# A change to a kernel

A Trainium2 kernel in raw Bass. Each change is traced through the code before it is run; then its result is given, and at the end why.

## The inputs

From the reference program:

~~~python
D_MODEL = 1024
BATCH = 1
SEQ = 256
DEPTH = 2
GRID_W = 64
CTX_LEN = 256
HEAD_DIM = 64
ATTN_SCALE = HEAD_DIM ** -0.5
NA_HEADS = 8
NA_WIDTH = NA_HEADS * HEAD_DIM
WIN_ROWS = 8
WIN_COLS = 16
QCOL_BLK = 16
KCOL_BAND = QCOL_BLK + WIN_COLS
POOL_WINDOWS = (2, 4, 8, 16)
POOL_GROUPS = 4
POOL_GW = 128
POOL_WIDTH = POOL_GROUPS * POOL_GW
SWA_HEADS = 8
SWA_KV_HEADS = 2
SWA_GROUP = SWA_HEADS // SWA_KV_HEADS
SWA_WIDTH = SWA_HEADS * HEAD_DIM
SWA_KV_WIDTH = SWA_KV_HEADS * HEAD_DIM
SWA_WINDOW = 128
SWA_BLK = 128
ROPE_THETA = 10000.0
ROPE_AXIS_DIM = HEAD_DIM // 2
N_BRANCHES = 3
BRANCH_W = 512
IN_DIM = 3 * NA_WIDTH + POOL_WIDTH + SWA_WIDTH + 2 * SWA_KV_WIDTH + N_BRANCHES * D_MODEL
N_GROUPS = 4
EXP_PER_GROUP = 8
N_EXPERTS = N_GROUPS * EXP_PER_GROUP
TOP_K = 2
D_EXPERT = 512
MOE_BLK = 128
N_MOD = 6
NORM_EPS = 1e-6
NEG_INF = -1e30
kernel_name = 'hybrid_natten_pool_swa_hmoe_dit'
_drawn_inputs = setup_inputs
def setup_inputs(seed: int = 0) -> dict:
    key = jax.random.key(seed)
    ks = jax.random.split(key, 23)
    f32 = jnp.float32
    def nrm(k, shape, std):
        return jax.random.normal(k, shape, f32) * std
    D = D_MODEL
    return {
        'x': nrm(ks[0], (BATCH, SEQ, D), 1.0),
        'c': nrm(ks[1], (BATCH, D), 1.0),
        'ctx': nrm(ks[2], (BATCH, CTX_LEN, D), 1.0),
        'c_ctx': nrm(ks[3], (D,), 1.0),
        'w_mod': nrm(ks[4], (DEPTH, D, N_MOD * D), D ** -0.5),
        'b_mod': nrm(ks[5], (DEPTH, N_MOD * D), 0.02),
        'norm1_g': 1.0 + nrm(ks[6], (DEPTH, D), 0.02),
        'norm2_g': 1.0 + nrm(ks[7], (DEPTH, D), 0.02),
        'w_in': nrm(ks[8], (DEPTH, D, IN_DIM), D ** -0.5),
        'rpb_a': nrm(ks[9], (DEPTH, NA_HEADS, 2 * WIN_ROWS - 1, 2 * WIN_COLS - 1), 0.5),
        'w_pool': nrm(ks[10], (DEPTH, POOL_GROUPS, POOL_GW, POOL_GW), POOL_GW ** -0.5),
        'pool_scale': 1.0 + nrm(ks[11], (DEPTH, POOL_WIDTH), 0.1),
        'sink_c': nrm(ks[12], (DEPTH, SWA_HEADS), 1.0),
        'w_branch': nrm(ks[13], (DEPTH, N_BRANCHES, BRANCH_W, D), BRANCH_W ** -0.5),
        'w_out': nrm(ks[14], (DEPTH, D, D), D ** -0.5),
        'w_router_group': nrm(ks[15], (DEPTH, D, N_GROUPS), D ** -0.5),
        'b_router_group': nrm(ks[16], (DEPTH, N_GROUPS), 0.01),
        'w_router_expert': nrm(ks[17], (DEPTH, D, N_EXPERTS), D ** -0.5),
        'b_router_expert': nrm(ks[18], (DEPTH, N_EXPERTS), 0.01),
        'w_exp_gate': nrm(ks[19], (DEPTH, N_EXPERTS, D, D_EXPERT), D ** -0.5),
        'w_exp_up': nrm(ks[20], (DEPTH, N_EXPERTS, D, D_EXPERT), D ** -0.5),
        'w_exp_down': nrm(ks[21], (DEPTH, N_EXPERTS, D_EXPERT, D), D_EXPERT ** -0.5),
        'final_g': 1.0 + nrm(ks[22], (D,), 0.02),
    }
def setup_inputs(seed=0):
    import zlib
    import numpy as np
    out = dict(_drawn_inputs(seed))
    spreads = {}
    factors = {'sink_c': 8.0, 'b_router_expert': 4.341, 'final_g': 8.031, 'b_router_group': 2.904}
    for name, (base, spread) in spreads.items():
        noise = np.random.default_rng([zlib.crc32(name.encode()), seed]).standard_normal(out[name].shape)
        drawn = base * np.exp(spread * noise) if base else spread * noise
        out[name] = jnp.asarray(drawn.astype(out[name].dtype))
    for name, factor in factors.items():
        out[name] = (out[name] * factor).astype(out[name].dtype)
    return out
~~~

## The kernel

This version passes the check below. Parts that the changes do not touch are left out, as marked.

~~~python
from contextlib import ExitStack
import concourse.bass as bass
from concourse import mybir
F32 = mybir.dt.float32
F32R = mybir.dt.float32r
BF16 = mybir.dt.bfloat16
I32 = mybir.dt.int32
U32 = mybir.dt.uint32
ALU = mybir.AluOpType
ACT = mybir.ActivationFunctionType
AX = mybir.AxisListType.X
P = 128
D = 1024
KC = D // P
SEQ = 256
NTOK = 2 * SEQ
DEPTH = 2
HD = 64
SBUF_TOP = 229344
HEADS = 8
ROWS, GW = 4, 64
SCALE = HD ** -0.5
IN_TILES = 5888 // P
COLS = {"aq": 0, "ak": 4, "av": 8, "u": 12, "cq": 16, "ck": 20, "cv": 21, "g": 22}
N_MOD = 6
MB = 384
MOD_BLOCKS, MBC = N_MOD * D // MB, MB // P
FIRST_MODS = -(-2 * D // MB)
WEIGHT_SLOTS = 6
DMA_SCRATCH = 4096
EPS = 1e-6
NEG = -1e30
RPB_REPEATS = GW + 1
NG, EPG = 4, 8
NE = NG * EPG
FE = 512
BLK = 64
HALF = BLK // 2
MORE = 32
AHEAD = 3
LATENT, CONTEXT = slice(0, SEQ), slice(SEQ, NTOK)
CONST_COLS = {"ident": 128, "rot": 128, "mean": 128, "cos": 256, "sin": 256, "colok": 64, "colneg": 64,
# ... lines 43 to 47 left out
NCONST = _at
class Signal:
    def __init__(self, sem, counts):
        self.sem, self.counts, self.n, self.seen = sem, counts, 0, {}
    def tick(self, *step, by=1):
        self.n += by
        self.seen[step] = self.n
        return by
    def at(self, *step):
        return self.counts[step] if self.counts else 1
def mixer_jobs(l):
    both = l == 0
# ... lines 60 to 100 left out
def hybrid_block(nc, t, out, counts=None):
    signals = {}
    y_rows = nc.dram_tensor("y_rows", (3 * NTOK + BLK, D), F32).ap()
    ctx = ExitStack()
    with ctx:
        def sb(name, shape, dt=F32):
            return ctx.enter_context(nc.sbuf_tensor(name, shape, dt))
        def signal(name):
            s = Signal(ctx.enter_context(nc.semaphore(name)), counts and counts[name])
            signals[name] = s
            return s
        def placed(name, shape, at, dt=F32):
            return nc.alloc_sbuf_tensor_at(name, shape, dt, offset=at)
        MOE_AT = SBUF_TOP - 96 * 1024
        ARENA_AT = MOE_AT - 46 * 1024
        HT_AT = ARENA_AT - 4 * KC * NTOK
        WS_AT = HT_AT - WEIGHT_SLOTS * 4 * D
        xt = sb("xt", [P, KC, NTOK])
        ht = placed("ht", [P, KC, NTOK], HT_AT)
        arena = placed("arena", [P, 46 * 256], ARENA_AT)
        moe = placed("moe", [P, 96 * 256], MOE_AT)
        ws = placed("ws", [P, WEIGHT_SLOTS, 8, P], WS_AT)
        aux = sb("aux", [P, 4, 512])
        mrow = sb("mrow", [P, 512])
        ident, rot, mean_w = sb("ident", [P, P]), sb("rot", [P, P]), sb("mean_w", [P, P])
        cos, sin = sb("cos", [P, SEQ]), sb("sin", [P, SEQ])
        colok, colneg = sb("colok", [P, GW]), sb("colneg", [P, GW])
        edge = sb("edge", [P, 4, 16])
        small = sb("small", [P, 32])
        tri_b, ones_b = sb("tri_b", [P, P], BF16), sb("ones_b", [P, P], BF16)
        cond = sb("cond", [P, KC, 32])
        colv = sb("colv", [P, 144])
        modv = sb("modv", [P, DEPTH, 2, N_MOD * KC])
        gain = sb("gain", [P, 2, 2, KC])
        half_gate = sb("half_gate", [P, 2, KC])
        sink, minus_sink = sb("sink", [P, DEPTH, HEADS]), sb("minus_sink", [P, DEPTH, HEADS])
        wr = sb("wr", [P, KC, NG + NE])
        br = sb("br", [P, NG + NE])
        stat = sb("stat", [P, 2, 16])
        eps = sb("eps", [P, 1])
        route_w = sb("route_w", [P, 2, 4])
        dest = sb("dest", [P, 2, 4], U32)
        slots1 = sb("slots1", [P, NTOK])
        n_of = sb("n_of", [1, NE], I32)
        start_of = sb("start_of", [1, NE], I32)
        ps = ctx.enter_context(nc.psum_tensor("ps", [P, 8, 512], F32))
        def part(base, kib, size, *dims, dt=F32):
            v = base[:, int(kib * 256):int((kib + size) * 256)]
            if dt is not F32:
                v = v.bitcast(dt)
            if len(dims) == 2:
                v = v.rearrange("p (a b) -> p a b", b=dims[1])
            if len(dims) == 3:
                v = v.rearrange("p (a b c) -> p a b c", b=dims[1], c=dims[2])
            return v
# ... lines 156 to 170 left out
        ysb = [part(arena, 40 + 2 * i, 2) for i in range(3)]
        sq_tile = [part(arena, 32 + 4 * i, 4, KC, P) for i in range(2)]
        yg = [[part(arena, 16 + 8 * i + 4 * k, 4) for k in range(2)] for i in range(2)]
        act_g = [aux[:, i, 0:256] for i in range(3)]
# ... lines 175 to 197 left out
        ck_raw, rt0, rt1 = prob[0][:, 0, :], prob[0][:, 1, 0:SEQ], prob[0][:, 1, SEQ:]
        sq, rs = [aux[:, i, :] for i in range(3)], aux[:, 3, :]
        swa = aux[:, 3, :].rearrange("p (q k) -> p q k", q=2)
        aux_flat = aux[:, :, :].rearrange("p a b -> p (a b)")
        pad = [aux_flat[:, i * 544:(i + 1) * 544].rearrange("p (s n) -> p s n", s=2) for i in range(2)]
        bias = [aux[:, i, :].rearrange("p (q r k) -> p q r k", q=2, r=ROWS) for i in range(4)]
        tile_bank, score_bank = [ps[:, i, :] for i in range(2)], ps[:, 2:4, :]
        prob_bank = ps[:, 4:6, :].rearrange("p b (k q) -> p (b k) q", q=SEQ)
        pv_bank, misc = ps[:, 6, :], ps[:, 7, :]
# ... lines 207 to 227 left out
        def mod_place(i):
            return i if i < FIRST_MODS else i % 2
        def width(l):
            return NTOK if l == 0 else SEQ
        def streams(l):
            return [(0, LATENT), (1, CONTEXT)] if l == 0 else [(0, LATENT)]
        def kt_of(kind, h):
            return (ck[HD * (h % 2):HD * (h % 2) + HD, h // 4, :] if kind == "c"
                    else ak[HD * (h % 2):HD * (h % 2) + HD, h // 2, :])
        def q_of(kind):
            return cq if kind == "c" else aq
        def v_of(kind, h, tile):
            return (cv[:, tile, HD * (h // 4):HD * (h // 4) + HD] if kind == "c"
                    else av[:, tile, HD * h:HD * h + HD])
# ... lines 242 to 265 left out
        def plan_banks():
            order = [("in", c) for c in range(KC)]
            for l in range(DEPTH):
                for j in mixer_jobs(l):
                    if j[0] == "tile":
                        order.append((l,) + j[1:])
                    if j[0] == "pool":
                        order += [(l, "pool", gr) for gr in range(4)]
                order += [(l, "g2", n) for n in range(KC)] + [(l, "wo", n) for n in range(KC)]
            return {step: i % 2 for i, step in enumerate(order)}
# ... lines 276 to 285 left out
        def high_part(i):
            return w_first if i in firsts else w_hi[:, i % 2]
        def ws_release(l, job):
            if job[0] == "tile":
                return g["tile_done"], (l, job[1], job[2])
            if job[0] == "pool":
                return g["pool_done"], (l, 3)
            if job[0] == "g2":
                return g["gate_done"], (l, job[1])
            if job[0] == "wb" and job[1] == 0 and l == 0:
                return g["branches_ab"], (l, job[2])
            if job[0] == "wb":
                return g["branch_done"], (l, job[2])
            return g["out_done"], (l, job[1])
        block = ctx.enter_context(nc.Block())
        @block.sync
        def _(sp):
            def const(name, dst):
                a, b = CONST_AT[name]
                sp.dma_start(dst, t["consts"][:, a:b]).then_inc(g["consts_in"].sem, g["consts_in"].tick(name, by=16))
# ... lines 306 to 313 left out
            a, b = CONST_AT["mean"]
            sp.dma_start(mean_w[:, :], t["consts"][:, a:b]).then_inc(g["mean_in"].sem, g["mean_in"].tick(by=16))
            sp.dma_start(vec_rows[0:96, 0, :], t["b_mod"].rearrange("l (a p) -> (l a) p", p=P)) \
                .then_inc(g["vecs_in"].sem, g["vecs_in"].tick(0, by=16))
# ... lines 318 to 325 left out
            def load_mod(l, n):
                i = len(mods)
                mods.append((l, n))
                if i >= FIRST_MODS:
                    last = i - FIRST_MODS if i < FIRST_MODS + 2 else i - 2
                    sp.wait_ge(g["modp_done"].sem, g["modp_done"].at(*mods[last]))
                at = mod_place(i)
                sp.dma_start(mw[at], t["w_mod"][l, n]).then_inc(mw_in[at].sem, mw_in[at].tick(l, n, by=16))
            def load_expert(e_src, slot, pieces=range(6)):
                for i in pieces:
                    if i < 4:
                        ks = slice(2 * i, 2 * i + 2)
                        sp.dma_start(wgu[slot][:, ks], e_src(t["w_exp_gate_up"])[:, ks]) \
                            .then_inc(gu_in[slot].sem, 16)
                    else:
                        ks = slice(2 * (i - 4), 2 * (i - 4) + 2)
                        sp.dma_start(wd[slot][:, ks, :], e_src(t["w_exp_down"])[:, ks, :]) \
                            .then_inc(wd_in[slot].sem, 16)
            held = []
            def load_weight(l, src, m, job):
                slot = len(held) % WEIGHT_SLOTS
                if len(held) >= WEIGHT_SLOTS:
                    last, step = held[-WEIGHT_SLOTS]
                    sp.wait_ge(last.sem, last.at(*step))
                sp.dma_start(ws[:, slot, 0:m, :], src).then_inc(ws_in[slot].sem, ws_in[slot].tick(l, job, by=16))
                held.append(ws_release(l, job))
# ... lines 352 to 372 left out
                        def source(w):
                            return w[l, bass.ds(2 * i + slot, 1)].rearrange("a p k n -> (a p) k n")
# ... lines 375 to 378 left out
            sp.wait_ge(g["fin_copied"].sem, g["fin_copied"].at(1))
            sp.wait_ge(g["prep"].sem, g["prep"].at("fin", 1))
            sp.dma_start(out[0].rearrange("(t p) d -> p t d", p=P), hr[:, 0:2, :]) \
                .then_inc(g["out_saved"].sem, g["out_saved"].tick(0, by=16))
            sp.wait_ge(g["out_saved"].sem, 16)
        @block.tensor
        def _(pe):
            free = {}
            def claim(bank):
                if bank in free:
                    s, step = free.pop(bank)
                    pe.wait_ge(s.sem, s.at(*step))
            def next_tile_bank(*step):
                claim(tile_banks[step])
                return tile_banks[step]
            def product(l, job, bank, cols, hi, lo, ready=None, rows=range(KC), hi_at=0):
                slot, w = ws_slots[(l, job)], w_hi[:, split_at[(l, job)] % 2]
                pe.wait_ge(g["w_lo_set"].sem, g["w_lo_set"].at(l, job))
                for i, k in enumerate(rows):
                    if ready:
                        pe.wait_ge(g[ready].sem, g[ready].at(l, k))
                    a_hi, a_lo = hi[:, hi_at + i, 0:cols], lo[:, i, 0:cols]
                    pe.matmul(ps[:, bank, 0:cols], w[:, k, :], a_hi, start=(i == 0), stop=False)
                    pe.matmul(ps[:, bank, 0:cols], w[:, k, :], a_lo, start=False, stop=False)
                    mm = pe.matmul(ps[:, bank, 0:cols], w_lo[:, slot, k, :], a_hi, start=False, stop=(k == rows[-1]))
                return mm
# ... lines 405 to 417 left out
            def weights(l, job):
                slot = ws_slots[(l, job)]
                pe.wait_ge(ws_in[slot].sem, ws_in[slot].at(l, job))
                return ws[:, slot]
# ... lines 422 to 440 left out
            def modp(l, n):
                i = n_mod[0]
                n_mod[0] += 1
                bank, at = (2 + i % 2 if i < FIRST_MODS else 7), mod_place(i)
                claim(bank)
                pe.wait_ge(mw_in[at].sem, mw_in[at].at(l, n))
                for k in range(KC):
                    q = k % 4
                    mm = pe.matmul(ps[32 * q:32 * q + 32, bank, 0:MB], cond[:, k, :], mw[at][:, k, :], start=(k < 4), stop=(k >= 4))
                mm.then_inc(g["modp_done"].sem, g["modp_done"].tick(l, n))
                free[bank] = (g["modp_copied"], (l, n))
            def modt(l, n):
                first = l == 0 and n < FIRST_MODS
                bank, rows = (4 + n % 2, mrows[n % 2]) if first else (7, mrow)
                if first:
                    pe.wait_ge(g["modp_copied"].sem, g["modp_copied"].at(l, n))
                claim(bank)
                for q in range(MBC):
                    mm = pe.transpose(ps[:, bank, q * P:(q + 1) * P], rows[:, q * P:(q + 1) * P], ident[:, :])
                mm.then_inc(g["modt_done"].sem, g["modt_done"].tick(l, n))
                free[bank] = (g["mod_summed"], (l, n))
            def mean(l, which, c):
                w = width(l) if which != "n1" else NTOK
                if c == 0:
                    claim(6)
                pe.wait_ge(g["sq_done"].sem, g["sq_done"].at(l, which, c))
                pe.matmul(pv_bank[:, 0:w], mean_w[:, :], sq[c % 3][:, 0:w], start=(c == 0), stop=(c == KC - 1)) \
                    .then_inc(g["mean_done"].sem, g["mean_done"].tick(l, which, c))
                if c == KC - 1:
                    free[6] = (g["rstd_sqrt"], (l, which))
# ... lines 471 to 480 left out
            for l in range(DEPTH):
# ... lines 482 to 620 left out
                for k in range(KC):
                    pe.wait_ge(g["norm_add"].sem, g["norm_add"].at(l, "n2", k))
                    mm = pe.matmul(ps[0:NG + NE, 6, 0:w_all], wr[:, k, :], ht[:, k, 0:w_all], start=(k == 0), stop=(k == KC - 1))
                mm.then_inc(g["logits_t"].sem, g["logits_t"].tick(l))
# ... lines 625 to 649 left out
                def pick_x(picks, tiles):
                    for tile in tiles:
                        for j in range(2):
                            mm = pe.matmul(ps[BLK * j:BLK * j + BLK, 0, :], picks[:, tile, :], hr[:, tile, 512 * j:512 * j + 512],
                                           start=(tile == 0), stop=(tile == nt - 1))
                    if tile == nt - 1:
                        mm.then_inc(g["xs_done"].sem, 1)
                def turn_x():
                    for c in range(4):
                        mm = pe.transpose(ps[:, 7, c * P:(c + 1) * P], xs[:, c * P:(c + 1) * P], ident[:, :])
                    mm.then_inc(g["xt_done"].sem, 1)
                def gate_up(bank, x, w):
                    for k in range(KC):
                        for j in range(2):
                            at = P * (k % 4) + BLK * (k // 4)
                            mm = pe.matmul(ps[BLK * j:BLK * j + BLK, bank, :].rearrange("p (g n) -> p g n", g=2), x[:, at:at + BLK],
                                           w[:, k, 512 * j:512 * j + 512].rearrange("p (g n) -> p g n", g=2), start=(k == 0), stop=(k == KC - 1))
                    mm.then_inc(g["gu_done"].sem, 1)
                def turn_h(src):
                    for c in range(2):
                        mm = pe.transpose(ps[:, 1, c * P:(c + 1) * P], src[:, c * P:(c + 1) * P], ident[:, :])
                    mm.then_inc(g["hidt_done"].sem, 1)
                def down(bank, src, w, sem):
                    for k in range(4):
                        for j in range(2):
                            mm = pe.matmul(ps[BLK * j:BLK * j + BLK, bank, :], src[:, k % 2, BLK * (k // 2):BLK * (k // 2) + BLK],
                                           w[:, k, 512 * j:512 * j + 512], start=(k == 0), stop=(k == 3))
                    mm.then_inc(sem, 1)
# ... lines 678 to 716 left out
                with pe.Fori(0, NE // 2) as i:
                    for s in range(2):
# ... lines 719 to 737 left out
                        pe.wait_ge(hid_done[s].sem, mine + 2)
                        turn_h(hid[s])
                        pick_x(pick[s], range(nt // 2, nt))
                        pe.wait_ge(g["hidt_copied"].sem, done + 1)
                        pe.wait_ge(y_copied[s].sem, mine + 1)
                        down(4 + s, hid_t[s], wd[s], down_done[s].sem)
                after = (l + 1, "n1") if l + 1 < DEPTH else (l, "fin")
                pe.wait_ge(y_copied[1].sem, 16 * (l + 1) + 1)
                def mean_tile(tile):
                    if tile == 0:
                        claim(6)
                    pe.wait_ge(g["sq_done"].sem, g["sq_done"].at(*after, tile))
                    for c in range(KC):
                        mm = pe.matmul(pv_bank[:, tile * P:(tile + 1) * P], mean_w[:, :], sq_tile[tile % 2][:, c, :],
                                       start=(c == 0), stop=(c == KC - 1))
                    mm.then_inc(g["mean_done"].sem, g["mean_done"].tick(*after, tile))
                for tile in range(nt):
                    banks = 2 + 2 * (tile % 2), 3 + 2 * (tile % 2)
                    for bank in banks:
                        claim(bank)
                    pe.wait_ge(g["comb"].sem, g["comb"].at(l, tile))
                    for c in range(KC):
                        mm = pe.transpose(ps[:, banks[c // 4], (c % 4) * P:(c % 4 + 1) * P], hr[:, tile, c * P:(c + 1) * P], ident[:, :])
                    mm.then_inc(g["comb_turned"].sem, g["comb_turned"].tick(l, tile))
                    for bank in banks:
                        free[bank] = (g["comb_added"], (l, tile))
                    if tile:
                        mean_tile(tile - 1)
                for bank in (2, 3, 4, 5):
                    claim(bank)
                mean_tile(nt - 1)
                free[6] = (g["rstd_sqrt"], after)
            for tile in range(2):
                for half in range(2):
                    for c in range(4):
                        pe.wait_ge(g["fin_scaled"].sem, g["fin_scaled"].at(4 * half + c))
                        mm = pe.transpose(ps[:, 2 + 2 * tile + half, c * P:(c + 1) * P],
                                          ht[:, 4 * half + c, tile * P:(tile + 1) * P], ident[:, :])
                    mm.then_inc(g["fin_turned"].sem, g["fin_turned"].tick(tile, half))
        @block.scalar
        def _(act):
            def chain(ins):
                ins.then_inc(g["achain"].sem, g["achain"].tick())
                act.wait_ge(g["achain"].sem, g["achain"].n)
# ... lines 782 to 786 left out
            def modp_copy(l, n):
                act.wait_ge(g["modp_done"].sem, g["modp_done"].at(l, n))
                if l == 0 and n < FIRST_MODS:
                    if n >= 2:
                        act.wait_ge(g["modt_done"].sem, g["modt_done"].at(l, n - 2))
                    src, dst = ps[:, 2 + n % 2, 0:MB], mrows[n % 2]
                else:
                    prev = (l, n - 1) if n else (l - 1, MOD_BLOCKS - 1)
                    act.wait_ge(g["modt_done"].sem, g["modt_done"].at(*prev))
                    src, dst = misc[:, 0:MB], mrow
                nc.scalar.activation(dst[:, 0:MB], src, ACT.Copy).then_inc(g["modp_copied"].sem, g["modp_copied"].tick(l, n))
            def squares(l, which):
                w = width(l) if which != "n1" else NTOK
                if which == "n1" and l == 0:
                    act.wait_ge(g["in_copied"].sem, g["in_copied"].at(KC - 2))
                    act.wait_ge(g["prep"].sem, g["prep"].at("xt", KC - 1))
                for c in range(KC):
                    if which == "n2":
                        act.wait_ge(g["added"].sem, g["added"].at(l, c))
                        round_weights(l, ("wo", c))
                    if c >= 3:
                        act.wait_ge(g["mean_done"].sem, g["mean_done"].at(l, which, c - 3))
                    nc.scalar.activation(sq[c % 3][:, 0:w], xt[:, c, 0:w], ACT.Square) \
                        .then_inc(g["sq_done"].sem, g["sq_done"].tick(l, which, c))
                root(l, which, KC - 1)
            def root(l, which, last):
                w = width(l) if which != "n1" else NTOK
                act.wait_ge(g["mean_done"].sem, g["mean_done"].at(l, which, last))
                nc.scalar.activation(rs[:, 0:w], pv_bank[:, 0:w], ACT.Sqrt, bias=eps[:, 0:1]) \
                    .then_inc(g["rstd_sqrt"].sem, g["rstd_sqrt"].tick(l, which))
            def round_weights(l, job, ahead=2):
                i = split_at[(l, job)] + ahead
                if i < len(split_order) and split_order[i][0] == l and (l == 0 or split_order[i][1] != ("g2", 1) or job[0] == "g2"):
                    round_item(i)
            def round_item(i):
                item = split_order[i]
                slot = ws_slots[item]
                act.wait_ge(ws_in[slot].sem, ws_in[slot].at(*item))
                if i >= 2 and i - 2 not in firsts:
                    last, step = ws_release(*split_order[i - 2])
                    act.wait_ge(last.sem, last.at(*step))
                m = 4 if item[1][:2] == ("wb", 8) else KC
                nc.scalar.activation(high_part(i)[:, 0:m], ws[:, slot, 0:m, :], ACT.Copy) \
                    .then_inc(g["w_hi_set"].sem, g["w_hi_set"].tick(*item))
            def round_first(l):
                for kind in ("ck", "cv"):
                    round_item(split_at[(l, ("tile", kind, 0))])
            def shift(l, which, first):
                for c in range(KC):
                    act.wait_ge(g["norm_mul"].sem, g["norm_mul"].at(l, which, c))
                    both = streams(0) if which == "n1" else streams(l)
                    for s, cols in both:
                        ins = nc.scalar.activation(ht[:, c, cols], ht[:, c, cols], ACT.Identity,
                                                   bias=modv[:, l, s, first + c:first + c + 1])
                    ins.then_inc(g["norm_add"].sem, g["norm_add"].tick(l, which, c))
                    if which == "n1":
                        act.wait_ge(g["norm_add"].sem, g["norm_add"].at(l, which, c))
                        nc.scalar.activation(ht_hi[:, c, :], ht[:, c, :], ACT.Copy) \
                            .then_inc(g["h_hi"].sem, g["h_hi"].tick(l, c))
            for l in range(DEPTH):
                w_all = width(l)
                if l == 0:
                    act.wait_ge(g["vec_ready"].sem, g["vec_ready"].at("eps"))
                if l == 0:
                    squares(l, "n1")
                if l == 0:
                    for n in range(FIRST_MODS):
                        if n == 4:
                            round_first(0)
                        modp_copy(0, n)
                shift(l, "n1", 0)
                round_item(split_at[(l, ("tile", "cq", 0))])
                for j in mixer_jobs(l):
# ... lines 860 to 938 left out
                def round_merged(n):
                    act.wait_ge(g["merged"].sem, g["merged"].at(l, n))
                    nc.scalar.activation(mt_hi[:, n, 0:w_all], mt[:, n, 0:w_all], ACT.Copy) \
                        .then_inc(g["mt_hi_set"].sem, g["mt_hi_set"].tick(l, n))
# ... lines 943 to 977 left out
                def save_rows(src, row, signal, first=0, rows=BLK):
                    for j in range(2):
                        at = BLK * j + first
                        act.dma_start(y_rows[bass.ds(row, rows), j * 512:(j + 1) * 512], src[at:at + rows, :]) \
                            .then_inc(signal.sem, 16)
                act.wait_ge(g["dest_set"].sem, g["dest_set"].at(l, 2))
                def save_more(row):
                    for j in range(4):
                        act.dma_start(y_rows[bass.ds(row, MORE), 256 * j:256 * j + 256], ysb[2][MORE * j:MORE * j + MORE, 0:256]) \
                            .then_inc(g["yo_saved"].sem, 16)
# ... lines 988 to 1031 left out
                            save_rows(ysb[s], act.snap(row + HALF, min_val=0, max_val=2 * NTOK), g["yt_saved"], first=HALF, rows=HALF)
                            act.reg_add(n_tails, n_tails, 1)
                        act.nop()
                act.wait_ge(y_saved[0].sem, 32 * 16 * (l + 1) + 32)
                act.wait_ge(y_saved[1].sem, 32 * 16 * (l + 1) + 32)
                act.wait_ge(g["yt_saved"].sem, act.snap(n_tails, min_val=0, max_val=64) * 32 + 32)
                act.wait_ge(g["yo_saved"].sem, act.snap(n_more, min_val=0, max_val=64) * 64 + 64)
                act.sem_inc(g["prep"].sem, g["prep"].tick("y", l))
                after = (l + 1, "n1") if l + 1 < DEPTH else (l, "fin")
                def square_tile(tile):
                    act.wait_ge(g["comb_added"].sem, g["comb_added"].at(l, tile))
                    if tile >= 2:
                        act.wait_ge(g["mean_done"].sem, g["mean_done"].at(*after, tile - 2))
                    nc.scalar.activation(sq_tile[tile % 2], xt[:, :, tile * P:(tile + 1) * P], ACT.Square) \
                        .then_inc(g["sq_done"].sem, g["sq_done"].tick(*after, tile))
                act.wait_ge(g["dest_set"].sem, g["dest_set"].at(l, 2))
                for tile in range(nt):
                    got = yg_got[tile % 2]
                    act.wait_ge(got.sem, got.at(l, tile, 1))
                    nc.scalar.activation(hr[:, tile, :], yg[tile % 2][0], ACT.Copy, scale=route_w[:, 0, tile:tile + 1]) \
                        .then_inc(g["comb_half"].sem, g["comb_half"].tick(l, tile))
                    if tile:
                        square_tile(tile - 1)
                if l + 1 < DEPTH:
                    round_first(l + 1)
                square_tile(nt - 1)
                root(*after, nt - 1)
            for tile in range(2):
                act.wait_ge(g["fin_turned"].sem, g["fin_turned"].at(tile, 1))
                nc.scalar.activation(hr[:, tile, 512:1024], ps[:, 3 + 2 * tile, :], ACT.Copy) \
                    .then_inc(g["prep"].sem, g["prep"].tick("fin", tile))
        @block.vector
        def _(dve):
            v = nc.vector
            def chain(ins):
                ins.then_inc(g["dchain"].sem, g["dchain"].tick())
                dve.wait_ge(g["dchain"].sem, g["dchain"].n)
            v.memset(eps[:, :], EPS).then_inc(g["vec_ready"].sem, g["vec_ready"].tick("eps"))
            chain(v.memset(cond[:, :, :], 0.0))
            chain(v.memset(ones_b[:, :], 1.0))
# ... lines 1072 to 1081 left out
            def mod_sum(l, n):
                dve.wait_ge(g["modt_done"].sem, g["modt_done"].at(l, n))
                cols = slice(MBC * n, MBC * n + MBC)
                src = ps[:, 4 + n % 2 if l == 0 and n < FIRST_MODS else 7, 0:MB]
                v.tensor_reduce(modv[:, l, :, cols], src.rearrange("p (q j r) -> p r q j", q=MBC, j=4)[:, 0:2], AX, ALU.add) \
                    .then_inc(g["mod_summed"].sem, g["mod_summed"].tick(l, n))
                dve.wait_ge(g["mod_summed"].sem, g["mod_summed"].at(l, n))
                bm = colv[:, 48 * l + MBC * n:48 * l + MBC * n + MBC].unsqueeze(1).broadcast_to([P, 2, MBC])
                v.tensor_tensor(modv[:, l, :, cols], modv[:, l, :, cols], bm, ALU.add) \
                    .then_inc(g["mod_ready"].sem, g["mod_ready"].tick(l, n))
            def leave_weights(l, job, ahead=2):
                i = split_at[(l, job)] + ahead
                if i < len(split_order) and split_order[i][0] == l and (l == 0 or split_order[i][1] != ("g2", 1) or job[0] == "g2"):
                    leave_item(i)
            def leave_item(i):
                item = split_order[i]
                dve.wait_ge(g["w_hi_set"].sem, g["w_hi_set"].at(*item))
                m = 4 if item[1][:2] == ("wb", 8) else KC
                v.tensor_tensor(w_lo[:, ws_slots[item], 0:m], ws[:, ws_slots[item], 0:m, :], high_part(i)[:, 0:m].bitcast(F32),
                                ALU.subtract).then_inc(g["w_lo_set"].sem, g["w_lo_set"].tick(*item))
            def gains(l, norm):
                dve.wait_ge(g["mod_ready"].sem, g["mod_ready"].at(l, (MOD_BLOCKS if l or norm else FIRST_MODS) - 1))
                first = KC * (1 + 3 * norm)
                for s in range(2):
                    ins = v.scalar_tensor_tensor(gain[:, norm, s, :], modv[:, l, s, first:first + KC], 1.0,
                                                 colv[:, 96 + 16 * norm + KC * l:96 + 16 * norm + KC * (l + 1)], ALU.add, ALU.mult)
                if norm:
                    chain(v.tensor_scalar(half_gate[:, :, :], modv[:, l, :, 2 * KC:3 * KC], 0.5, None, ALU.mult))
                else:
                    chain(ins)
            def reciprocal_rms(l, which):
                w = width(l) if which != "n1" else NTOK
                dve.wait_ge(g["rstd_sqrt"].sem, g["rstd_sqrt"].at(l, which))
                v.reciprocal(rs[:, 0:w], rs[:, 0:w]).then_inc(g["rstd_done"].sem, g["rstd_done"].tick(l, which))
                dve.wait_ge(g["rstd_done"].sem, g["rstd_done"].at(l, which))
            def leave_h(l, c):
                dve.wait_ge(g["h_hi"].sem, g["h_hi"].at(l, c))
                v.tensor_tensor(ht_lo[:, c, :], ht[:, c, :], ht_hi[:, c, :].bitcast(F32), ALU.subtract) \
                    .then_inc(g["h_lo"].sem, g["h_lo"].tick(l, c))
            def scale_norm(l, which):
                w = width(l) if which != "n1" else NTOK
                for c in range(KC):
                    if which == "fin":
                        v.scalar_tensor_tensor(ht[:, c, 0:w], xt[:, c, 0:w], colv[:, 128 + c:129 + c], rs[:, 0:w], ALU.mult, ALU.mult) \
                            .then_inc(g["fin_scaled"].sem, g["fin_scaled"].tick(c))
                        continue
                    for s, cols in (streams(0) if which == "n1" else streams(l)):
                        ins = v.scalar_tensor_tensor(ht[:, c, cols], xt[:, c, cols], gain[:, int(which == "n2"), s, c:c + 1],
                                                     rs[:, cols], ALU.mult, ALU.mult)
                    ins.then_inc(g["norm_mul"].sem, g["norm_mul"].tick(l, which, c))
                    if which == "n1" and c >= 2:
                        leave_h(l, c - 2)
                if which == "n1":
                    leave_h(l, KC - 2)
                    leave_h(l, KC - 1)
            def leave_first(l):
                for kind in ("ck", "cv"):
                    leave_item(split_at[(l, ("tile", kind, 0))])
            reciprocal_rms(0, "n1")
            for n in range(FIRST_MODS):
                if n == 4:
                    leave_first(0)
                mod_sum(0, n)
            for l in range(DEPTH):
                w_all = width(l)
                gains(l, 0)
                if l:
                    gains(l, 1)
                    leave_first(l)
                    reciprocal_rms(l, "n1")
                scale_norm(l, "n1")
                leave_item(split_at[(l, ("tile", "cq", 0))])
                if l == 0:
                    dve.wait_ge(g["consts_in"].sem, g["consts_in"].at("tri"))
                    chain(v.tensor_copy(tri_b[:, :], arena[:, 0:P]))
                last_tr = {}
                for j in mixer_jobs(l):
                    if j[0] == "tile" and j[1] != "ck":
                        leave_weights(l, j)
                    elif j[0] == "rope":
# ... lines 1162 to 1168 left out
                        else:
                            for kv in range(2):
                                rows = slice(HD * kv, HD * kv + HD)
                                for half in range(2):
                                    to = slice(HD * half, HD * half + HD)
                                    v.tensor_copy(ck[to, kv, CONTEXT], ck_raw[rows, CONTEXT])
                                    ins = v.tensor_tensor(ck[to, kv, LATENT], rt0[rows], rt1[rows], ALU.add)
                        ins.then_inc(g["rope_out"].sem, g["rope_out"].tick(l, kind, c))
                        dve.wait_ge(g["rope_out"].sem, g["rope_out"].at(l, kind, c))
                    elif j[0] == "qk":
# ... lines 1179 to 1189 left out
                        if s == "x":
                            for hh in range(2):
                                add = swa[:, h % 2, :] if kind == "c" else bias[h % 4][:, hh].rearrange("p r k -> p (r k)")
                                v.tensor_tensor_reduce(pb[:, hh, 0:SEQ], score_bank[:, hh, 0:SEQ], add, 1.0, NEG, ALU.add, ALU.max,
                                                       st[:, 8 + hh:9 + hh])
# ... lines 1195 to 1234 left out
                def leave_merged(n):
                    dve.wait_ge(g["mt_hi_set"].sem, g["mt_hi_set"].at(l, n))
                    v.tensor_tensor(mt_lo[:, n, 0:w_all], mt[:, n, 0:w_all], mt_hi[:, n, 0:w_all].bitcast(F32), ALU.subtract) \
                        .then_inc(g["mt_lo_set"].sem, g["mt_lo_set"].tick(l, n))
# ... lines 1239 to 1273 left out
                def tmp(at, *dims):
                    a = r[:, at:at + dims[0] * (dims[1] if len(dims) > 1 else 1)]
                    return a.rearrange("p (a b) -> p a b", b=dims[1]) if len(dims) > 1 else a
                def spread(a, m):
                    return a.unsqueeze(2).broadcast_to([P, nt, m])
# ... lines 1279 to 1297 left out
                def top_one_hot(values, best, score, order, top, out, m):
                    chain(v.tensor_reduce(best, values, AX, ALU.max))
                    chain(v.tensor_tensor(score, values, spread(best, m), ALU.is_ge))
                    chain(v.tensor_tensor(score, score, order.unsqueeze(1).broadcast_to([P, nt, m]), ALU.mult))
                    chain(v.tensor_reduce(top, score, AX, ALU.max))
                    chain(v.tensor_tensor(out, score, spread(top, m), ALU.is_equal))
# ... lines 1304 to 1328 left out
                def set_pick(dst, e, first, signal):
                    n = dst.shape[2]
                    v.tensor_tensor(dst[:, 0:nt, :], place1[:, 0:nt, bass.ds(e, 1)].broadcast_to([P, nt, n]),
                                    slots1[:, bass.ds(first, n)].unsqueeze(1).broadcast_to([P, nt, n]), ALU.is_equal) \
                        .then_inc(signal.sem, 1)
                def copy_xs():
                    v.tensor_copy(xs, ps[:, 0, :]).then_inc(g["xs_copied"].sem, 1)
                def copy_xg(i):
                    v.tensor_copy(xg[i], ps[:, 7, :]).then_inc(g["xt_copied"].sem, 1)
# ... lines 1338 to 1355 left out
                chain(v.tensor_reduce(p_grp, gexp, AX, ALU.add))
                chain(v.reciprocal(p_grp, p_grp))
                chain(v.tensor_scalar(w_sum, gap, 1.0, None, ALU.add))
                chain(v.reciprocal(w_sum, w_sum))
                chain(v.tensor_tensor(route_w[:, 0, 0:nt], p_grp, w_sum, ALU.mult))
                v.tensor_tensor(route_w[:, 1, 0:nt], route_w[:, 0, 0:nt], gap, ALU.mult) \
# ... lines 1362 to 1397 left out
                def add_tile(tile):
                    cols, s = slice(tile * P, (tile + 1) * P), tile // 2
                    dve.wait_ge(g["comb_turned"].sem, g["comb_turned"].at(l, tile))
                    for c in range(KC):
                        ins = v.scalar_tensor_tensor(xt[:, c, cols], ps[:, 2 + 2 * (tile % 2) + c // 4, (c % 4) * P:(c % 4 + 1) * P],
                                                     modv[:, l, s, 5 * KC + c:5 * KC + c + 1], xt[:, c, cols], ALU.mult, ALU.add)
                    ins.then_inc(g["comb_added"].sem, g["comb_added"].tick(l, tile))
                for tile in range(nt):
                    dve.wait_ge(g["comb_half"].sem, g["comb_half"].at(l, tile))
                    v.scalar_tensor_tensor(hr[:, tile, :], yg[tile % 2][1], route_w[:, 1, tile:tile + 1], hr[:, tile, :], ALU.mult, ALU.add) \
                        .then_inc(g["comb"].sem, g["comb"].tick(l, tile))
                    if tile:
                        add_tile(tile - 1)
                add_tile(nt - 1)
                dve.wait_ge(g["comb_added"].sem, g["comb_added"].at(l, nt - 1))
            reciprocal_rms(DEPTH - 1, "fin")
            scale_norm(DEPTH - 1, "fin")
            for tile in range(2):
                dve.wait_ge(g["fin_turned"].sem, g["fin_turned"].at(tile, 0))
                v.tensor_copy(hr[:, tile, 0:512], ps[:, 2 + 2 * tile, :]).then_inc(g["fin_copied"].sem, g["fin_copied"].tick(tile))
        @block.gpsimd
        def _(pool):
            q = nc.gpsimd
            def chain(ins):
                ins.then_inc(g["pchain"].sem, g["pchain"].tick())
                pool.wait_ge(g["pchain"].sem, g["pchain"].n)
            for l in range(DEPTH):
                w_all = width(l)
                nt = w_all // P
                if l:
                    pool.wait_ge(g["routed"].sem, g["routed"].at(l - 1))
                for i, (dst, src) in enumerate((
# ... lines 1430 to 1433 left out
                    pool.dma_start(dst, src).then_inc(g["router_in"].sem, g["router_in"].tick(l, i, by=16))
                pool.wait_ge(g["norm_mul"].sem, g["norm_mul"].at(l, "n1", KC - 1))
                a, b = CONST_AT["swa"]
                pool.dma_start(aux[:, 3, :], t["consts"][:, a:b]).then_inc(g["swa_in"].sem, g["swa_in"].tick(l, by=16))
# ... lines 1438 to 1460 left out
                def load_bias(h):
                    if h >= 4:
                        pool.wait_ge(g["max_done"].sem, g["max_done"].at(l, "a", "x", h - 4))
                    elif h == 3:
                        pool.wait_ge(g["max_done"].sem, g["max_done"].at(l, "c", "x", HEADS - 1))
                    for hh in range(2):
                        for j in range(2):
                            row = 7 - (2 * (h % 2) + j)
                            at = ((l * HEADS + 2 * (h // 2) + hh) * 15 + row) * RPB_REPEATS * 31 + 15
                            src = bass.AP(rpb.tensor, at, [[30, GW], [RPB_REPEATS * 31, ROWS], [1, GW]])
                            pool.dma_start(bias[h % 4][GW * j:GW * j + GW, hh], src) \
                                .then_inc(bias_in[h % 4].sem, bias_in[h % 4].tick(l, h, hh, j, by=16))
                load_bias(0)
# ... lines 1474 to 1494 left out
    def put(name, a):
        lo, hi = CONST_AT[name]
        a = np.asarray(a, np.float32).reshape(P, -1)
        c[:, lo:lo + a.shape[1]] = a
# ... lines 1499 to 1533 left out
_INS = ["x", "c", "ctx", "c_ctx", "w_mod", "b_mod", "norm1_g", "norm2_g", "w_in", "rpb_a", "w_pool", "pool_scale",
# ... lines 1535 to 1550 left out
def kernel(**inputs):
# ... lines 1552 to 1556 left out
    arrays["in_rpb_a_dram"] = _np.tile(inputs["rpb_a"], (1, 1, 1, RPB_REPEATS))
    arrays["in_consts_dram"] = constants()
    def build(counts):
        nc = _bacc.Bacc("TRN2", target_bir_lowering=False, num_devices=1, dynamic_dma_scratch_size=DMA_SCRATCH)
        t = {n[3:-5]: nc.dram_tensor(n, a.shape, _mybir.dt.from_np(a.dtype), kind="ExternalInput").ap() for n, a in arrays.items()}
        out = nc.dram_tensor("out_0_dram", (1, SEQ, D), F32, kind="ExternalOutput").ap()
        return nc, hybrid_block(nc, t, out, counts)
# ... lines 1564 to 1568 left out
~~~

## The check

Each version is built for the chip and then run in the instruction-level simulator with its race detector on. The run must end, and the outputs must be finite and agree with the reference within bounds. A version can fail by a data race, a semaphore race, a deadlock, NaN or inf, wrong values, a read of memory that it has not written, or a refusal by the build. The simulator fills memory that was never written with NaN and refuses most reads of bytes that still belong to an earlier tile.

## Change 1, to the kernel above

~~~diff
--- before.py
+++ after.py
@@ -138,6 +138,7 @@
         br = sb("br", [P, NG + NE])
         stat = sb("stat", [P, 2, 16])
         eps = sb("eps", [P, 1])
+        root_one = sb("root_one", [P, 1])
         route_w = sb("route_w", [P, 2, 4])
         dest = sb("dest", [P, 2, 4], U32)
         slots1 = sb("slots1", [P, NTOK])
@@ -766,7 +767,7 @@
                 for bank in (2, 3, 4, 5):
                     claim(bank)
                 mean_tile(nt - 1)
-                free[6] = (g["rstd_sqrt"], after)
+                free[6] = (g["rstd_sqrt"], after + (nt - 1,))
             for tile in range(2):
                 for half in range(2):
                     for c in range(4):
@@ -800,6 +801,8 @@
                 if which == "n1" and l == 0:
                     act.wait_ge(g["in_copied"].sem, g["in_copied"].at(KC - 2))
                     act.wait_ge(g["prep"].sem, g["prep"].at("xt", KC - 1))
+                if which == "n2":
+                    load_roots()
                 for c in range(KC):
                     if which == "n2":
                         act.wait_ge(g["added"].sem, g["added"].at(l, c))
@@ -808,12 +811,13 @@
                         act.wait_ge(g["mean_done"].sem, g["mean_done"].at(l, which, c - 3))
                     nc.scalar.activation(sq[c % 3][:, 0:w], xt[:, c, 0:w], ACT.Square) \
                         .then_inc(g["sq_done"].sem, g["sq_done"].tick(l, which, c))
-                root(l, which, KC - 1)
-            def root(l, which, last):
-                w = width(l) if which != "n1" else NTOK
+                root(l, which, KC - 1, slice(0, w))
+            def root(l, which, last, cols, *tile):
                 act.wait_ge(g["mean_done"].sem, g["mean_done"].at(l, which, last))
-                nc.scalar.activation(rs[:, 0:w], pv_bank[:, 0:w], ACT.Sqrt, bias=eps[:, 0:1]) \
-                    .then_inc(g["rstd_sqrt"].sem, g["rstd_sqrt"].tick(l, which))
+                nc.scalar.activation(rs[:, cols], pv_bank[:, cols], ACT.Sqrt, bias=eps[:, 0:1]) \
+                    .then_inc(g["rstd_sqrt"].sem, g["rstd_sqrt"].tick(l, which, *tile))
+            def load_roots():
+                nc.scalar.activation(root_one[:, :], eps[:, :], ACT.Sqrt)
             def round_weights(l, job, ahead=2):
                 i = split_at[(l, job)] + ahead
                 if i < len(split_order) and split_order[i][0] == l and (l == 0 or split_order[i][1] != ("g2", 1) or job[0] == "g2"):
@@ -1038,12 +1042,15 @@
                 act.wait_ge(g["yo_saved"].sem, act.snap(n_more, min_val=0, max_val=64) * 64 + 64)
                 act.sem_inc(g["prep"].sem, g["prep"].tick("y", l))
                 after = (l + 1, "n1") if l + 1 < DEPTH else (l, "fin")
+                def root_tile(tile):
+                    root(*after, tile, slice(tile * P, (tile + 1) * P), tile)
                 def square_tile(tile):
                     act.wait_ge(g["comb_added"].sem, g["comb_added"].at(l, tile))
                     if tile >= 2:
                         act.wait_ge(g["mean_done"].sem, g["mean_done"].at(*after, tile - 2))
                     nc.scalar.activation(sq_tile[tile % 2], xt[:, :, tile * P:(tile + 1) * P], ACT.Square) \
                         .then_inc(g["sq_done"].sem, g["sq_done"].tick(*after, tile))
+                load_roots()
                 act.wait_ge(g["dest_set"].sem, g["dest_set"].at(l, 2))
                 for tile in range(nt):
                     got = yg_got[tile % 2]
@@ -1052,10 +1059,13 @@
                         .then_inc(g["comb_half"].sem, g["comb_half"].tick(l, tile))
                     if tile:
                         square_tile(tile - 1)
+                    if tile >= 2:
+                        root_tile(tile - 2)
                 if l + 1 < DEPTH:
                     round_first(l + 1)
                 square_tile(nt - 1)
-                root(*after, nt - 1)
+                root_tile(nt - 2)
+                root_tile(nt - 1)
             for tile in range(2):
                 act.wait_ge(g["fin_turned"].sem, g["fin_turned"].at(tile, 1))
                 nc.scalar.activation(hr[:, tile, 512:1024], ps[:, 3 + 2 * tile, :], ACT.Copy) \
@@ -1114,6 +1124,12 @@
                 dve.wait_ge(g["rstd_sqrt"].sem, g["rstd_sqrt"].at(l, which))
                 v.reciprocal(rs[:, 0:w], rs[:, 0:w]).then_inc(g["rstd_done"].sem, g["rstd_done"].tick(l, which))
                 dve.wait_ge(g["rstd_done"].sem, g["rstd_done"].at(l, which))
+            def reciprocal_tile(l, which, tile):
+                cols = slice(tile * P, (tile + 1) * P)
+                dve.wait_ge(g["rstd_sqrt"].sem, g["rstd_sqrt"].at(l, which, tile))
+                v.reciprocal(rs[:, cols], rs[:, cols]).then_inc(g["rstd_done"].sem, g["rstd_done"].tick(l, which, tile))
+                if tile == (4 if which == "n1" else 2) - 1:
+                    dve.wait_ge(g["rstd_done"].sem, g["rstd_done"].at(l, which, tile))
             def leave_h(l, c):
                 dve.wait_ge(g["h_hi"].sem, g["h_hi"].at(l, c))
                 v.tensor_tensor(ht_lo[:, c, :], ht[:, c, :], ht_hi[:, c, :].bitcast(F32), ALU.subtract) \
@@ -1148,7 +1164,8 @@
                 if l:
                     gains(l, 1)
                     leave_first(l)
-                    reciprocal_rms(l, "n1")
+                    for tile in range(2, 4):
+                        reciprocal_tile(l, "n1", tile)
                 scale_norm(l, "n1")
                 leave_item(split_at[(l, ("tile", "cq", 0))])
                 if l == 0:
@@ -1408,9 +1425,12 @@
                         .then_inc(g["comb"].sem, g["comb"].tick(l, tile))
                     if tile:
                         add_tile(tile - 1)
+                    if tile >= 2:
+                        reciprocal_tile(l + 1, "n1", tile - 2)
                 add_tile(nt - 1)
                 dve.wait_ge(g["comb_added"].sem, g["comb_added"].at(l, nt - 1))
-            reciprocal_rms(DEPTH - 1, "fin")
+            for tile in range(2):
+                reciprocal_tile(DEPTH - 1, "fin", tile)
             scale_norm(DEPTH - 1, "fin")
             for tile in range(2):
                 dve.wait_ge(g["fin_turned"].sem, g["fin_turned"].at(tile, 0))
~~~

### Trace

1. The diff, in order.
- New SBUF tensor `root_one`, [P, 1] F32.
- PE: the key left in `free[6]` becomes `after + (nt - 1,)`.
- ACT `squares`: calls `load_roots()` when `which == "n2"`.
- ACT `root`: takes `cols` and an optional tile; reads `pv_bank` (bank 6), writes `rs` (`aux[:, 3]`), ticks `rstd_sqrt`.
- ACT `load_roots`: Sqrt of `eps` into `root_one`, with no increment.
- ACT tail of a layer: `root_tile`, a `load_roots()`, `root_tile(tile - 2)` inside the loop, and two more roots after it.
- DVE: new `reciprocal_tile`. Layer 1 starts with tiles 2 and 3, the combine loop does tiles 0 and 1, and the final norm uses tiles 0 and 1.

2. Is there space for `root_one`? The lowest placed tensor is `ws` at 229344 - 98304 - 47104 - 16384 - 24576 = 42976. The printed `sb` tensors are:
- `xt` 16384, `aux` 8192, `mrow` 2048, three matrices 1536, `cos` and `sin` 2048, `colok` and `colneg` 512;
- `edge` 256, `small` 128, the bf16 pair 512, `cond` 1024, `colv` 576, `modv` 768, `gain` 128, `half_gate` 64;
- the sinks 128, `wr` 1152, `br` 144, `stat` 128, `eps` 4, `route_w` and `dest` 64, `slots1` 2048, `n_of` and `start_of` 256.

The sum is 38100 bytes. With the 4096 of scratch counted below them it is 42196, which leaves at most 780. Four bytes, or 32 if rounded, fit.

3. Are the operands of `load_roots` written and legal? `eps` is written by the DVE memset that ticks `vec_ready` "eps", and ACT waits on it at l == 0 before anything else. Both operands are SBUF F32 [P, 1]. No instruction reads `root_one`. Its repeated writes are all by ACT, whose queue the Trainium skill's PSUM page calls strict FIFO, so ACT's later `sq_done` increments cover each of them, and ACT waits for a `mean_done` that PE increments after such a `sq_done` before it writes `root_one` again. The bias is the default, which is legal for Sqrt. This closes.

4. Do the semaphore keys match? At l = 0, `after` is (1, "n1") and nt = 4. ACT ticks `rstd_sqrt` with (1, "n1", 0), (1, "n1", 1), (1, "n1", 2), (1, "n1", 3). DVE asks for tiles 0 and 1 in the loop through `reciprocal_tile(l + 1, "n1", tile - 2)` at tile = 2 and 3, then for 2 and 3 at the next layer's start. At l = 1, `after` is (1, "fin") and nt = 2. ACT ticks tiles 0 and 1 after the loop, and DVE asks for those. PE's `free[6]` asks for (1, "n1", 3) or (1, "fin", 1), both existing. The (l, "n2") and (0, "n1") calls still tick without a tile, and `squares` supplies `slice(0, w)`. Every key has one tick.

5. Does `reciprocal_tile` leave its results ordered before `scale_norm`? Tiles 0 to 2 carry increments, and only the last waits. The "n1" test gives 3 and the "fin" test gives 1. The final wait's count includes the earlier increments of the same in-order engine, so all columns of `rs` are complete before `scale_norm` reads them. Each reciprocal waits for the root of its own columns. ACT's writes to other columns of `rs` are disjoint SBUF bytes, so they do not overlap.

6. Can the new waits form a cycle at nt = 4?
- ACT tile 1: copies `hr[1]`, then `square_tile(0)` needs `comb_added(0)`. DVE issues that in its tile 1 after `comb(1)`, which needs only ACT's `comb_half(1)`.
- PE tile 1: turns tile 1 after `comb(1)`, then `mean_tile(0)` after `sq_done(0)`.
- ACT tile 2: `comb_half(2)`, `square_tile(1)`, then `root_tile(0)`, which waits for `mean_done(0)`. PE delivers that without needing anything from this point on.
- DVE tile 2: `comb(2)`, `add_tile(1)`, then `reciprocal_tile(0)`, which needs `root_tile(0)`. ACT's square of tile 1 needs only `add_tile(1)`, already issued.
- ACT tile 3: `root_tile(1)` needs `mean_done(1)`, from PE tile 2 after `comb(2)` and `sq_done(1)`.

The tail has `square_tile(3)`, `root_tile(2)`, `root_tile(3)`. PE's last claims need `comb_added(3)` at most, and its `mean_tile(3)` needs `sq_done(3)`. No cycle forms.

7. Who else uses bank 6 while `root_tile(0)` reads it? `pv_bank = ps[:, 6, :]`. Every `mean_tile` writes `pv_bank[:, tile * P:(tile + 1) * P]`, over all 128 partitions of that one bank, and `claim(6)` runs only `if tile == 0`. Before the change, ACT's only read of the bank in this phase came after `mean_done(..., nt - 1)`, when no matmul into it remained.

Now the order at ACT tile 2 is `square_tile(1)`, incrementing `sq_done(1)`, and then `root_tile(0)`, reading columns 0 to 127. PE at its tile 2 issues `mean_tile(1)` after waiting for `comb(2)` and `sq_done(1)`, and writes columns 128 to 255 of bank 6.

8. Could another path order that read against that write?
- `comb(2)` follows `comb_half(2)`, which ACT issued before `square_tile(1)`, so it says nothing about `root_tile(0)`.
- `sq_done(1)` is incremented by the instruction in front of the root.
- PE's claims of banks 2 and 3 at tile 2 wait for `comb_added(0)`, also earlier.
- The root waits for `mean_done(0)`, which orders it after `mean_tile(0)` only. `mean_done(1)` is not in its wait.
- DVE's `reciprocal_tile(0)` does follow the root, but `comb(2)` was issued before it.

Neither access is ordered after the other. Once `sq_done(1)` lands, both engines may enter bank 6 together.

9. Do disjoint columns save it? The Trainium skill's PSUM page states that two engines on one bank and one 32-partition quadrant at once raise a collision, even at disjoint columns, and that colliding reads return wrong data. Here both accesses cover all four quadrants.

10. Other trips. At ACT tile 3, `root_tile(1)` follows `square_tile(2)`, and `mean_tile(2)` may run beside it. PE tile 3 waits for `comb(3)`, which DVE issues after `reciprocal_tile(0)`. That orders `root_tile(0)` before `mean_tile(2)`, but not `root_tile(1)`. In the tail, `root_tile(2)` comes after `square_tile(3)`, while `mean_tile(3)` waits only for `sq_done(3)` and the claims. At l = 1, `root_tile(0)` follows `square_tile(1)`, and `mean_tile(1)` has the same freedom.

11. Do the `start` flags of a later tile harm the data of an earlier one? `start=(c == 0)` clears the written bits over the bank, not the data, and tile 0's group was finished by then. The values stay, so this is no separate fault.

12. Weighing. Space, keys, new operands and waits close. What remains is that PE writes into bank 6 while ACT reads it, unordered at each early root from layer 0's combine phase on. The missing order holds on every schedule, while the overlap in time depends on when the engines arrive. The forecast is a PSUM bank conflict reported as a data race, first between `root_tile(0)` and `mean_tile(1)` of layer 0.

Verdict before the run: it fails with a data race (chance of passing: 14 in 100).

### Result

The version failed with a data race.

~~~text
PsumBankConflict: PSUM bank conflict (core 0): PE WRITE(ps) and the earlier Activation READ(ps) both use PSUM bank 6, partitions 0-31, and nothing orders them: the earlier instruction is Activation instruction #603 and engine PE is only synchronized with Activation instructions through #602.
Prior Instruction I-7668 : ACT Activation wait:S[mean_done]>=17 out=[dt.float32@aux_set+1536:[[2048, 128], [1, 128]]] in=[dt.float32@ps_set+3072:[[4096, 128], [1, 128]], dt.float32@eps_set:[[1, 128], [1, 1]], 1, 0] func=ActivationFunctionType.Sqrt  update:S[rstd_sqrt]++1
Current Instruction I-4022 :  PE Matmult wait:S[sq_done]>=18 out=[dt.float32@ps_set+3200:[[4096, 128], [1, 128]]] in=[dt.float32@arena_50_set+9216:[[11776, 128], [1, 128]], dt.float32@mean_w_set:[[128, 128], [1, 128]]] start_tensor_calc=True stop_tensor_calc=False tile_size=(128, 128) tile_position=(0, 0) 
~~~

## Trying a fix

Trace steps 7 to 10 found it. Activation #603, waiting for mean_done >= 17, is `root_tile(0)`; PE I-4022, at sq_done >= 18 and ps+3200, is `mean_tile(1)`. PE is synchronized only through #602, `square_tile(1)`. Each later `mean_tile` must wait for the preceding root.

~~~diff
--- before.py
+++ after.py
@@ -749,4 +749,6 @@
                         claim(6)
                     pe.wait_ge(g["sq_done"].sem, g["sq_done"].at(*after, tile))
+                    if tile:
+                        pe.wait_ge(g["rstd_sqrt"].sem, g["rstd_sqrt"].at(*after, tile - 1))
                     for c in range(KC):
                         mm = pe.matmul(pv_bank[:, tile * P:(tile + 1) * P], mean_w[:, :], sq_tile[tile % 2][:, c, :],
~~~

Each bank 6 read now ends before the next tile's matmuls, at both layers. The new wait is satisfiable: ACT's `root_tile(tile - 1)` needs only `mean_done(tile - 1)` and squares or additions fed by transposes already issued, including `square_tile(3)` in the tail. Keys exist once each and no space is added. The remaining risk is a left-out user of `aux[:, 3]` that overlaps the earlier roots, which the first race could have hidden. Chance of passing: 88 in 100.

The patched version passed the check.

The run confirms that the patched version passes; it was not run on a chip. The patch cures the fault and keeps the early roots. It gives up a root's overlap with the next tile's mean, and the PE instructions queued behind that mean wait with it. Issuing each root before the next square would also order them (untested). "needs only" is false for `root_tile(2)`: `round_first`'s waits also precede it in ACT's queue, though PE's `sq_done(3)` wait already covers them. The feared conflict over `aux[:, 3]` did not appear.

## Why change 1 failed

The rule is the Trainium skill's PSUM page's: two engines in one bank and quadrant at the same time collide, even on disjoint columns. The original kernel had one root in this phase of each layer, after `mean_done` of tile nt - 1, so no matmul of the series remained to meet the read. By that page a chip would be harmed whenever the two overlap in time, with an error status and, mostly, wrong data read; not run.

The trace in hindsight. The forecast was right. Steps 7 and 8 decided it: they named the pair and eliminated `comb(2)`, `sq_done(1)` and the claims of banks 2 and 3 as ordering paths. Step 9 supplied the rule on disjoint columns. The sum of 38100 bytes and the 780 left in step 2 recount correctly. The failing run settles which pair is reported first. It did not reach the later pairs of step 10, though the code supports them, and the patch orders those too. The patched version keeps the early roots and `load_roots`, so the checks of keys, cycles and space in steps 2 to 6 agree with its pass in the simulator.

To carry over. When a PSUM read that used to follow the last matmul of a series is moved between them, look for a wait, or a chain of waits, that orders each later matmul into the same bank and quadrant after the read. Disjoint columns do not replace it.
